# A change to a kernel

A Trainium2 kernel in Tile. Each change is traced through the code before it is run; then its result is given, and at the end why.

## The inputs

From the reference program:

~~~python
D_MODEL = 2048
BATCH = 1
SEQ = 256
DEPTH = 2
CTX_LEN = 256
GRID_W = 64
N_MOD = 6
NORM_EPS = 1e-6
NEG_INF = -1e30
ATTN_HEAD_DIM = 128
ATTN_Q_HEADS = (D_MODEL // 2) // ATTN_HEAD_DIM
ATTN_KV_HEADS = max(1, ATTN_Q_HEADS // 4)
ATTN_GROUP = ATTN_Q_HEADS // ATTN_KV_HEADS
WINDOW = 128
ATTN_BLOCK = 128
ROPE_THETA = 10000.0
GDN_HEAD_DIM = 128
GDN_HEADS = (D_MODEL // 2) // GDN_HEAD_DIM
GDN_CONV = 5
DELTA_CHUNK = 64
N_DIR = 2
FOURIER_GROUPS = 8
FOURIER_GROUP_DIM = D_MODEL // FOURIER_GROUPS
FFN_HIDDEN = -(-(8 * D_MODEL) // (3 * 256)) * 256
ATTN_W = ATTN_Q_HEADS * ATTN_HEAD_DIM
KV_W = ATTN_KV_HEADS * ATTN_HEAD_DIM
GDN_W = GDN_HEADS * GDN_HEAD_DIM
IN_SPLITS = (ATTN_W, KV_W, KV_W, 3 * GDN_W, GDN_W, N_DIR * GDN_HEADS, N_DIR * GDN_HEADS)
IN_WIDTH = sum(IN_SPLITS)
IN_OFFSETS = tuple(int(o) for o in np.cumsum(IN_SPLITS)[:-1])
MIX_WIDTH = ATTN_W + GDN_W
kernel_name = 'hybrid_swa_gdn_fourier_dit_trunk'
~~~

The reference program's inputs, by name, type and shape:

~~~text
x: float32 [1, 256, 2048]
c: float32 [1, 2048]
ctx: float32 [1, 256, 2048]
c_ctx: float32 [2048]
w_ada: float32 [2, 2048, 12288]
b_ada: float32 [2, 12288]
g_pre_mix: float32 [2, 2048]
g_post_mix: float32 [2, 2048]
g_pre_ffn: float32 [2, 2048]
g_post_ffn: float32 [2, 2048]
w_in: float32 [1, 2048, 5664]
w_conv: float32 [1, 5, 3072]
attn_sink: float32 [1, 8]
gdn_a_log: float32 [1, 2, 8]
gdn_dt_bias: float32 [1, 2, 8]
gdn_norm: float32 [1, 128]
w_out_mix: float32 [1, 2048, 2048]
w_fourier: float32 [1, 2048, 2048]
w_gate: float32 [2, 2048, 5632]
w_up: float32 [2, 2048, 5632]
w_down: float32 [2, 5632, 2048]
~~~

## The kernel

This version passes the check below. Parts that the changes do not touch are left out, as marked.

~~~python
import math
from contextlib import ExitStack
import numpy as np
import concourse.bass as bass
import concourse.tile as tile
from concourse import mybir
from concourse._compat import with_exitstack
F32 = mybir.dt.float32
F32R = mybir.dt.float32r
BF16 = mybir.dt.bfloat16
AF = mybir.ActivationFunctionType
ALU = mybir.AluOpType
AX = mybir.AxisListType
P = 128
D = 2048
KC = D // P
SEQ = 256
HID = 5632
NJ = HID // 512
JA = 6
EPS = 1e-6
HD = 128
NEG = -1.0e30
SQ = HD ** -0.5
N_PE_ADA = 18
def ada_split():
    order = []
    for k in range(KC):
        for m in range(2):
            order.append((m, k))
    pe = [(i * N_PE_ADA) // 32 != ((i + 1) * N_PE_ADA) // 32 for i in range(32)]
    return order, pe
@with_exitstack
def trunk(ctx: ExitStack, tc: tile.TileContext, a: dict, dbg=None, stop=None):
# ... lines 35 to 37 left out
    sb = ctx.enter_context(tc.tile_pool(name="sb", bufs=1))
    ps = ctx.enter_context(tc.tile_pool(name="ps", bufs=1, space=bass.MemoryType.PSUM))
    dr = ctx.enter_context(tc.tile_pool(name="dr", bufs=2, space=bass.MemoryType.DRAM))
    uid = [0]
    def T(shape, tag, bufs, dt=F32):
        uid[0] += 1
        return sb.tile(list(shape), dt, tag=tag, bufs=bufs, name=f"{tag}_{uid[0]}")
    def C(shape, name, dt=F32):
        return sb.tile(list(shape), dt, tag=name, bufs=1, name=name)
    def big(shape, dt=F32):
        return T(shape, "S16", 4, dt)
    def t4(shape, dt=F32):
        return T(shape, "T4", 3, dt)
    def kch(shape, dt=F32):
        return T(shape, "KCH", 2, dt)
    def ktok(shape, dt=F32):
        return T(shape, "KTOK", 2, dt)
    def vtok(shape, dt=F32):
        return T(shape, "VTOK", 2, dt)
    def zt(shape, dt=F32):
        return T(shape, "ZT", 2, dt)
    def at(shape, dt=F32):
        return T(shape, "A", 1, dt)
    def qch(shape, dt=F32):
        return T(shape, "QCH", 2, dt)
    def e2(shape, dt=F32):
        return T(shape, "E2", 3, dt)
    def c2(shape, dt=F32):
        return T(shape, "C2", 3, dt)
    def acc():
        uid[0] += 1
        return ps.tile([P, 512], F32, tag="acc", bufs=4, name=f"acc_{uid[0]}")
    def sm():
        uid[0] += 1
        return ps.tile([P, 512], F32, tag="sm", bufs=4, name=f"sm_{uid[0]}")
    clock = [0.0]
    def mm(out, l, r, start, stop):
        clock[0] += max(64, int(np.prod(r.shape[1:]))) * (4 if r.dtype == F32 else 1) / 2400.0
        nc.tensor.matmul(out, l, r, start=start, stop=stop)
    def col(n):
        return T([P, 8], "col", 12)[:, 0:n]
    V = nc.vector
    S = nc.scalar
    def split(hi, lo, src):
        S.activation(hi, src, AF.Copy)
        V.tensor_sub(lo, src, hi.bitcast(F32))
    rate = [0.0, 0.0]
    pool_share = [0, 0]
    def load_w(src, n=1024):
        raw = T([P, 1024], "raw", 3)
# ... lines 88 to 102 left out
    ident = C([P, P], "ident")
# ... lines 104 to 112 left out
    identb = C([P, P], "identb", BF16)
# ... lines 114 to 120 left out
    maskd = []
# ... lines 122 to 139 left out
    smallr = C([P, 3, 16], "smallr")
# ... lines 141 to 143 left out
    def bcast_cols(dst, cols):
        n = len(cols)
        for q in range(0, n, 4):
            p = sm()
            m = min(4, n - q)
            for i in range(m):
                mm(p[:, i * P:(i + 1) * P], cols[q + i].to_broadcast([P, P]), ident, True, True)
            S.activation(dst(q, m), p[:, 0:m * P], AF.Copy)
# ... lines 152 to 158 left out
    def ada_dot(w, rows, dst, junk):
        V.scalar_tensor_tensor(out=junk, in0=w, scalar=1.0, in1=rows, op0=ALU.mult,
                               op1=ALU.mult, accum_out=dst)
# ... lines 162 to 178 left out
    def bg(n):
        for _ in range(n):
            if ada_n[0] < 320:
                next(ada_it)
                ada_n[0] += 1
    def ada_until(mods):
        bg(max(0, 32 * mods - ada_n[0]))
    def rstd(ssq, n, dim):
        r = col(n)
        v = col(n)
        V.tensor_scalar(v, ssq, 1.0 / dim, EPS, ALU.mult, ALU.add)
        S.activation(r, v, AF.Sqrt)
        V.reciprocal(r, r)
        q = col(n)
        V.tensor_tensor(out=q, in0=r, in1=r, op=ALU.mult)
        V.tensor_tensor(out=q, in0=q, in1=v, op=ALU.mult)
        V.tensor_scalar(q, q, -0.5, 1.5, ALU.mult, ALU.add)
        V.tensor_tensor(out=r, in0=r, in1=q, op=ALU.mult)
        return r
# ... lines 198 to 219 left out
    def sraw():
        tag, bufs = (("raw", 3), ("araw", 2), ("OG", 2))[(0, 1, 0, 2, 0, 1, 2)[nraw[0] % 7]]
        nraw[0] += 1
        return T([P, 1024], tag, bufs)
    def mod_h(scale, shift, src, hi, lo):
        S.activation(hi, src, AF.Identity, scale=scale, bias=shift)
        tmp = T([P, 256], "K1", 3)
        V.tensor_scalar(tmp, src, scale, shift, ALU.mult, ALU.add)
        V.tensor_sub(lo, tmp, hi.bitcast(F32))
    def mm3(out, w, wsl, s, k, first, last, off):
        wh, wl = w
        o = out[:, off:off + 256]
        mm(o, wh[:, wsl], hT[s][0][:, k, :], first, False)
        mm(o, wl[:, wsl], hT[s][0][:, k, :], False, False)
        mm(o, wh[:, wsl], hT[s][1][:, k, :], False, last)
    def mm3w(out, w, wsl, k, first, last):
        mm3(out, w, wsl, 1, k, first, False, 0)
        mm3(out, w, wsl, 0, k, False, last, 256)
    p0 = [acc() for _ in range(4)]
    p0q = sm()
    pab = sm()
    ip = idd = 0
    def mod_k(k):
        for s in range(2):
            src = mc[:, 0] if s == 0 else mcc
            V.scalar_tensor_tensor(out=sc1[:, s, k:k + 1], in0=src[:, 1, k:k + 1], scalar=1.0,
                                   in1=gains[:, 0, 0, k:k + 1], op0=ALU.add, op1=ALU.mult)
            mod_h(sc1[:, s, k:k + 1], src[:, 0, k:k + 1],
                  xnT[k // 2][:, k % 2, (1 - s) * 256:(2 - s) * 256],
                  hT[s][0][:, k], hT[s][1][:, k])
    def proj_k(k):
        w = load_w(a["w_g0"][k], 800)
        for b in range(4):
            mm3w(p0[b], w, slice(b * P, (b + 1) * P), k, k == 0, k == KC - 1)
        mm3(p0q, w, slice(4 * P, 5 * P), 0, k, k == 0, False, 0)
        mm3(p0q, w, slice(5 * P, 6 * P), 0, k, False, k == KC - 1, 256)
        mm3w(pab[0:32], w, slice(6 * P, 6 * P + 32), k, k == 0, k == KC - 1)
    for i, (m, k) in enumerate(order):
        if on_pe[i]:
# ... lines 259 to 267 left out
            V.tensor_tensor(out=mcc[:, m, k:k + 1], in0=p[:, 1:2], in1=bada[:, 0, m, k:k + 1], op=ALU.add)
        else:
            for h in range(2):
                raw = sraw()
                nc.sync.dma_start(raw, a["ada_d"][idd, h])
                jk = e2([P, 1024], BF16)
                ada_dot(raw, cb[:, h], aacc[:, 0, m, k, h:h + 1], jk)
                ada_dot(raw, ccb[h], aacc[:, 1, m, k, h:h + 1], jk)
            idd += 1
            for s in range(2):
                dst = mc[:, 0, m, k:k + 1] if s == 0 else mcc[:, m, k:k + 1]
                V.scalar_tensor_tensor(out=dst, in0=aacc[:, s, m, k, 0:1], scalar=aacc[:, s, m, k, 1:2],
                                       in1=bada[:, 0, m, k:k + 1], op0=ALU.add, op1=ALU.add)
# ... lines 281 to 285 left out
    def exp_fine(x, shape):
# ... lines 287 to 289 left out
        dims = {c: v for c, v in zip("abc", shape[1:])}
        v = lambda t: t[:, 0:n].rearrange(pat, **dims) if len(shape) > 2 else t[:, 0:n]
        y, l = v(T([P, 256], "K1", 3)), v(T([P, 256], "K1", 3))
        S.activation(y, x, AF.Exp)
        V.tensor_scalar_max(l, y, 1e-30)
        S.activation(l, l, AF.Ln)
        V.tensor_tensor(out=l, in0=x, in1=l, op=ALU.subtract)
        V.tensor_scalar(l, l, -1e-3, 1e-3, ALU.max, ALU.min)
        V.scalar_tensor_tensor(out=y, in0=l, scalar=1.0, in1=y, op0=ALU.add, op1=ALU.mult)
        return y
    abT = e2([32, 512])
    S.activation(abT, pab[0:32], AF.Copy)
    pabt = sm()
    for c in range(4):
        nc.tensor.transpose(pabt[:, c * 32:(c + 1) * 32], abT[:, c * P:(c + 1) * P], ident[0:32, 0:32])
    pv = pabt[:, 0:128].rearrange("p (c k) -> p c k", c=4)
    zz = C([P, 2, 4, 16], "gz")
    V.tensor_tensor(out=zz[:, 0], in0=pv[:, :, 0:16],
                    in1=smallr[:, 0:1, :].to_broadcast([P, 4, 16]), op=ALU.add)
    V.tensor_scalar_mul(zz[:, 1], pv[:, :, 16:32], -1.0)
    za = T([P, 256], "K1", 3)[:, 0:128].rearrange("p (a b c) -> p a b c", a=2, b=4)
    V.tensor_scalar_mul(za, zz, -1.0)
    V.tensor_tensor(out=za, in0=za, in1=zz, op=ALU.min)
    za = exp_fine(za, [P, 2, 4, 16])
    S.activation(za, za, AF.Ln, bias=1.0)
    V.scalar_tensor_tensor(out=zz, in0=zz, scalar=0.0, in1=za, op0=ALU.max, op1=ALU.add)
    ea = exp_fine(smallr[:, 1, :], [P, 16])
    gg = C([P, 4, 8, 2], "gg")
    V.scalar_tensor_tensor(out=gg.rearrange("p c h d -> p c (h d)"), in0=zz[:, 0], scalar=-1.0,
# ... lines 319 to 325 left out
    for d in range(2):
        gd = T([P, 32], "gd", 2)
        V.tensor_copy(gd.rearrange("p (c h) -> p c h", c=4), gg[:, :, :, d])
        mm(pgc[:, d * 32:(d + 1) * 32], tri[:, d, :], gd, True, True)
        mm(pgc[:, 64 + d * 32:96 + d * 32], ones, gd, True, True)
        V.tensor_copy(gc[:, :, :, d], pgc[:, d * 32:(d + 1) * 32].rearrange("p (c h) -> p c h", c=4))
        V.tensor_copy(gl[:, :, :, d], pgc[:, 64 + d * 32:96 + d * 32].rearrange("p (c h) -> p c h", c=4))
    V.scalar_tensor_tensor(out=lbmg.rearrange("p c h d -> p c (h d)"), in0=zz[:, 1], scalar=-1.0,
                           in1=gc.rearrange("p c h d -> p c (h d)"), op0=ALU.mult, op1=ALU.subtract)
    S.activation(egc, gc, AF.Exp)
    S.activation(egl, gl, AF.Exp)
    def conv_silu(p, blk, dst, n):
        ca = c2([P, n, 256])
        pv = p[:, 0:n * 256].rearrange("p (s t) -> p s t", s=n)
        S.activation(ca, pv, AF.Copy, scale=wconv[:, blk, 2:3])
        for j in (0, 1, 3, 4):
            o = j - 2
            lo, hi = max(0, -o), min(256, 256 - o)
            V.scalar_tensor_tensor(out=ca[:, :, lo:hi], in0=pv[:, :, lo + o:hi + o],
                                   scalar=wconv[:, blk, j:j + 1], in1=ca[:, :, lo:hi],
                                   op0=ALU.mult, op1=ALU.add)
        S.activation(dst, ca.rearrange("p s t -> p (s t)"), AF.Silu)
    ogdn = [None, None]
    heads = {}
    def gdn_alloc(g):
        heads[g] = dict(K=kch([P, 2, 512]), Kt=ktok([P, 2, 4, HD]), Vt=vtok([P, 2, 4, HD]), Q=qch([P, 2, 256]),
                        lk=T([P, 2, 4], "lk", 2), lq=T([P, 2, 2], "lq", 2))
        return heads[g]
    def turn(dst, src, tok_mul=None):
        p = sm()
        for c in range(4):
            nc.tensor.transpose(p[:, c * P:(c + 1) * P], src[:, c * P:(c + 1) * P], ident)
        S.activation(dst.rearrange("p c d -> p (c d)"), p, AF.Copy)
    def fin_k(H, g, hh, p):
        conv_silu(p, 8 + 2 * g + hh, H["K"][:, hh], 2)
        yield 6
        turn(H["Kt"][:, hh], H["K"][:, hh])
        sq = e2([P, 4, HD])
        V.tensor_tensor(out=sq, in0=H["Kt"][:, hh], in1=H["Kt"][:, hh], op=ALU.mult)
        V.tensor_reduce(out=H["lk"][:, hh], in_=sq, op=ALU.add, axis=AX.X)
    def fin_v(H, g, hh, p):
        vc = e2([P, 512])
        conv_silu(p, 16 + 2 * g + hh, vc, 2)
        yield 6
        turn(H["Vt"][:, hh], vc)
    def fin_q(H, g, hh, p):
        conv_silu(p, 2 * g + hh, H["Q"][:, hh], 1)
        yield 5
        sq = T([P, 256], "K1", 3)
        V.tensor_tensor(out=sq, in0=H["Q"][:, hh], in1=H["Q"][:, hh], op=ALU.mult)
        yield 2
        pq = sm()
        for c in range(2):
            mm(pq[:, c:c + 1], sq[:, c * P:(c + 1) * P], ones[:, 0:1], True, True)
        V.tensor_copy(H["lq"][:, hh], pq[:, 0:2])
    todo = []
    done = set()
    def add(gen, name=None):
        todo.append([gen, clock[0], name])
    def step():
        for t in list(todo):
            if t[1] <= clock[0]:
                d = next(t[0], None)
                if d is None:
                    todo.remove(t)
                    done.add(t[2])
                else:
                    t[1] = clock[0] + d
    def drain(name=None):
        while todo and (name is None or name not in done):
            clock[0] = max(clock[0], min(t[1] for t in todo))
            step()
    def gdn_proj(g):
        if g >= 2:
            drain(f"core{g - 2}")
        H = gdn_alloc(g)
        for fin, base, n in ((fin_k, 8, 2), (fin_v, 16, 2), (fin_q, 0, 1)):
            for hh in range(2):
                p = acc()
                for hf in range(2):
                    w = load_w(a["w_gdn"][base + 2 * g + hh, hf])
                    for kk in range(8):
                        k = hf * 8 + kk
                        sl = slice(kk * P, (kk + 1) * P)
                        if n == 2:
                            mm3w(p, w, sl, k, k == 0, k == KC - 1)
                        else:
                            mm3(p, w, sl, 0, k, k == 0, k == KC - 1, 0)
                        if kk % 2 == 1:
                            step()
                add(fin(H, g, hh, p), f"fin{g}")
        add(gdn_core(g), f"core{g}")
    def bl(i, n=32):
        return slice(n * i, n * i + n)
    def gdn_core(g):
        yield 12
        while g > 0 and f"core{g - 1}" not in done:
            yield 1
        H = heads[g]
        K, Kt, Vt, Q = H["K"], H["Kt"], H["Vt"], H["Q"]
        hs = slice(2 * g, 2 * g + 2)
        gs = T([P, 128], "gsc", 2)
        off = [0]
        def sc_(*shape):
            n = int(np.prod(shape))
            v = gs[:, off[0]:off[0] + n]
            off[0] += n
            if len(shape) == 2:
                return v.rearrange("p (c h) -> p c h", c=shape[0])
            return v.rearrange("p (c h d) -> p c h d", c=shape[0], h=shape[1])
# ... lines 436 to 438 left out
        so1 = sc_(2, 2, 2)
        S.activation(lk, H["lk"].rearrange("p h c -> p c h"), AF.Ln, bias=epsc)
        S.activation(lq, H["lq"].rearrange("p h c -> p c h"), AF.Ln, bias=epsc)
        S.activation(rk, lk, AF.Exp, scale=-0.5)
        S.activation(nk, lk[:, 2:4], AF.Exp, scale=0.5)
        S.activation(rq, lq, AF.Exp, scale=-0.5)
        for d in range(2):
            V.scalar_tensor_tensor(out=R[:, :, :, d], in0=lk, scalar=-0.5, in1=gc[:, :, hs, d],
# ... lines 447 to 449 left out
        yield 3
        V.tensor_scalar_mul(rq, rq, SQ)
        V.tensor_tensor(out=so2, in0=nk, in1=rq, op=ALU.mult)
        for d in range(2):
# ... lines 454 to 456 left out
        V.tensor_tensor(out=dvs, in0=B, in1=gl[:, :, hs, :], op=ALU.add)
        S.activation(dvs, dvs, AF.Exp)
        prow = sm()
        for c in range(4):
            nc.tensor.transpose(prow[0:4, c * P:(c + 1) * P], R[:, c].rearrange("p h d -> p (h d)"), ident)
        split(rowhl[0:4], rowhl[32:36], prow[0:4, :])
        yield 3
        Z = [zt([P, 4, 2, P]) for _ in range(2)]
        Zv = [Z[d].rearrange("p c h f -> p (c h) f") for d in range(2)]
        A = at([P, 2, 2, 2, P])
        for hh in range(2):
            pg = sm()
            for c in range(4):
                cs = slice(c * P, (c + 1) * P)
                mm(pg[:, cs], K[:, hh, cs], K[:, hh, cs], True, True)
            pk = sm()
            for c in range(2):
                mm(pk[:, c * P:(c + 1) * P], K[:, hh, 256 + c * P:256 + (c + 1) * P],
                   Q[:, hh, c * P:(c + 1) * P], True, True)
            for d in range(2):
                q = hh * 2 + d
                pe = sm()
                mm(pe, selr[:, q, :], rowhl, True, False)
                for c in range(4):
                    mm(pe[:, c * P:(c + 1) * P], identb, maskd[d], False, c == 3)
                E = e2([P, 4, P])
                for c in range(4):
                    S.activation(E[:, c], pe[:, c * P:(c + 1) * P], AF.Exp, bias=B[:, c, hh, d:d + 1])
                V.tensor_tensor(out=Z[d][:, :, hh, :], in0=E, in1=pg.rearrange("p (c f) -> p c f", c=4), op=ALU.mult)
                V.tensor_tensor(out=A[:, d, hh], in0=E[:, 2:4], in1=pk[:, 0:256].rearrange("p (c f) -> p c f", c=2),
                                op=ALU.mult)
                yield 2.4
        Zc = c2([P, 2, 8, 32])
        Zd1 = T([P, 8, 32], "K1", 3)
        for b in range(4):
# ... lines 492 to 494 left out
        Y = t4([64, 32, 32])
        Yf = Y.rearrange("p r c -> p (r c)")
        nc.gpsimd.memset(Yf, 0.0)
        nc.gpsimd.memset(Yf[:, 0:1024:33], 1.0)
        yield 2.5
        dz = dr.tile([2, 8, 4, 32, 32], F32, tag="dz", name=f"dz{g}")
# ... lines 501 to 516 left out
        dy = dr.tile([2, 2, 8, 4, 32, 32], F32, tag="dy", name=f"dy{g}")
# ... lines 518 to 520 left out
        YD = t4([P, 2, 2, 8, 32])
        S.dma_start(YD.rearrange("p i d e c -> p (i d e) c"), dy.rearrange("i d e b r c -> (b r) (i d e) c"))
        yield 4.5
        Y64 = T([P, 8, 64], "Y64", 1)
        nc.gpsimd.memset(Y64, 0.0)
        pairs = [[(0, 1), (2, 3)], [(1, 0), (3, 2)]]
        pQ = sm()
        pQv = pQ[:, 0:256].rearrange("p (e f) -> p e f", e=8)
        for e in range(8):
            for d in range(2):
                for (p_, q_) in pairs[d]:
                    mm(pQv[bl(q_), e], Zv[d][bl(p_), e, bl(q_)], YD[bl(p_), 1 - d, d, e], True, True)
        Qs = T([P, 8, 32], "K1", 3)
        V.tensor_copy(Qs, pQv)
        for d in range(2):
            for b in range(4):
                S.activation(Zv[d][bl(b), :, bl(b)], YD[bl(b), d, d], AF.Copy)
                if b // 2 == d:
                    o = (b % 2) * 32
# ... lines 540 to 545 left out
        for e in range(8):
            for d in range(2):
                for i, (p_, q_) in enumerate(pairs[d]):
                    mm(pPv[bl(p_), e], Qs[bl(q_), e], YD[bl(q_), d, d, e], True, True)
                    if i == d:
                        mm(pTv[bl(q_), e], YD[bl(q_), d, d, e], Qs[bl(q_), e], True, True)
        for d in range(2):
            for i, (p_, q_) in enumerate(pairs[d]):
                S.activation(Zv[d][bl(p_), :, bl(q_)], pPv[bl(p_)], AF.Copy, scale=-1.0)
                if i == d:
                    o = (p_ % 2) * 32
# ... lines 557 to 560 left out
        for e in range(8):
            for d in range(2):
                p_, q_ = (0, 1) if d == 0 else (1, 0)
                mm(pQv[bl(q_, 64), e], Zv[d][bl(p_, 64), e, bl(q_, 64)], Y64[bl(p_, 64), e], True, True)
        Q6 = e2([P, 8, 64])
        V.tensor_copy(Q6, pQv)
        yield 2
        pP = sm()
        pPv = pP.rearrange("p (e f) -> p e f", e=8)
        for e in range(8):
            for d in range(2):
                p_, q_ = (0, 1) if d == 0 else (1, 0)
                mm(pPv[bl(p_, 64), e], Q6[bl(q_, 64), e], Zv[d][bl(q_, 64), e, bl(q_, 64)], True, True)
        for d in range(2):
            p_, q_ = (0, 1) if d == 0 else (1, 0)
            S.activation(Zv[d][bl(p_, 64), :, bl(q_, 64)], pPv[bl(p_, 64)], AF.Copy, scale=-1.0)
        yield 2
        if ogdn[0] is None:
            for t in range(2):
                ogdn[t] = T([P, 8, HD], "OG", 2)
        seqs = [(0, 1, 2, 3), (1, 0, 3, 2)]
        chains = [(hh * 2 + d, hh, d) for hh in range(2) for d in range(2)]
        St = T([P, 4, HD], "St", 1)
        for t in range(4):
            if t > 0:
                r = T([P, 4, HD], "rw", 2)
                pks = sm()
                for q, hh, d in chains:
                    c = seqs[d][t]
                    mm(pks[:, bl(q, P)], K[:, hh, bl(c, P)], St[:, q], True, True)
                for q, hh, d in chains:
                    c = seqs[d][t]
                    V.scalar_tensor_tensor(out=r[:, q], in0=pks[:, bl(q, P)], scalar=ner[:, c, hh, d:d + 1],
                                           in1=Vt[:, hh, c], op0=ALU.mult, op1=ALU.add)
                yield 2
            pw = sm()
            for q, hh, d in chains:
                c = seqs[d][t]
                mm(pw[:, bl(q, P)], Z[d][:, c, hh, :], r[:, q] if t > 0 else Vt[:, hh, c], True, True)
            if t < 3:
                dv = T([P, 4, HD], "rw", 2)
                for q, hh, d in chains:
                    c = seqs[d][t]
                    S.activation(dv[:, q], pw[:, bl(q, P)], AF.Copy, scale=dvs[:, c, hh, d:d + 1])
            if t >= 2:
                w = e2([P, 4, HD])
                S.activation(w.rearrange("p q f -> p (q f)"), pw, AF.Copy)
                pqs = sm()
                for q, hh, d in chains:
                    mm(pqs[:, bl(q, P)], Q[:, hh, bl(seqs[d][t] - 2, P)], St[:, q], True, True)
            yield 2
            if t < 3:
                pS = sm()
                for q, hh, d in chains:
                    mm(pS[:, bl(q, P)], Kt[:, hh, seqs[d][t]], dv[:, q], True, True)
                for q, hh, d in chains:
                    c = seqs[d][t]
                    if t == 0:
                        V.tensor_copy(St[:, q], pS[:, bl(q, P)])
                    else:
                        V.scalar_tensor_tensor(out=St[:, q], in0=St[:, q], scalar=egl[:, c, 2 * g + hh, d:d + 1],
                                               in1=pS[:, bl(q, P)], op0=ALU.mult, op1=ALU.add)
            if t >= 2:
                paw = sm()
                for q, hh, d in chains:
                    mm(paw[:, bl(q, P)], A[:, d, hh, seqs[d][t] - 2], w[:, q], True, True)
                for q, hh, d in chains:
                    c = seqs[d][t] - 2
                    o = ogdn[c][:, 2 * g + hh]
                    if t == 2:
                        S.activation(o, pqs[:, bl(q, P)], AF.Copy, scale=so1[:, c, hh, d:d + 1])
                    else:
                        V.scalar_tensor_tensor(out=o, in0=pqs[:, bl(q, P)], scalar=so1[:, c, hh, d:d + 1], in1=o,
                                               op0=ALU.mult, op1=ALU.add)
                    V.scalar_tensor_tensor(out=o, in0=paw[:, bl(q, P)], scalar=so2[:, c, hh:hh + 1], in1=o,
                                           op0=ALU.mult, op1=ALU.add)
            yield 2
    def proj(warr, npair, lhs, ntile):
        out = [acc() for _ in range(ntile)]
        for kp in range(npair):
            wh, wl = load_w(warr[kp])
            for kk in range(2):
                k = 2 * kp + kk
                sl = slice(kk * 512, (kk + 1) * 512)
                for t in range(ntile):
                    h, l = lhs(k, t)
                    mm(out[t], h, wh[:, sl], k == 0, False)
                    mm(out[t], h, wl[:, sl], False, False)
                    mm(out[t], l, wh[:, sl], False, k == 2 * npair - 1)
                step()
        return out
    def lhs_x(k, t):
        return tuple(hT[0][i][:, k, t * P:(t + 1) * P] for i in range(2))
    def lhs_kv(k, t):
        s, u = (1, t) if t < 2 else (0, t - 2)
        return tuple(hT[s][i][:, k, u * P:(u + 1) * P] for i in range(2))
    rope = C([P, 2, 3, 64], "rope")
    nc.gpsimd.dma_start(rope, a["k_rope"])
    def do_rope(dst, src, nh, t):
        sv = src.rearrange("p (h f) -> p h f", f=64)
        dv_ = dst.rearrange("p (h f) -> p h f", f=64)
        tmp = e2([P, nh * 2, 64])
        V.tensor_tensor(out=dv_, in0=sv, in1=rope[:, t, 0:1, :].to_broadcast([P, nh * 2, 64]), op=ALU.mult)
        V.tensor_tensor(out=tmp[:, 0::2], in0=sv[:, 1::2], in1=rope[:, t, 1:2, :].to_broadcast([P, nh, 64]), op=ALU.mult)
        V.tensor_tensor(out=tmp[:, 1::2], in0=sv[:, 0::2], in1=rope[:, t, 2:3, :].to_broadcast([P, nh, 64]), op=ALU.mult)
        V.tensor_tensor(out=dv_, in0=dv_, in1=tmp, op=ALU.add)
    dq = dr.tile([2, P, 4, 256], F32, tag="dq", name="dq", bufs=1)
    dk = dr.tile([P, 2, 4, P], F32, tag="dk", name="dk", bufs=1)
    dvv = dr.tile([P, 4, 256], F32, tag="dv", name="dvv", bufs=1)
    dzs = dr.tile([2, 2, P, 512], F32, tag="dzs", name="dzs", bufs=1)
    def fin_kv(pkv):
        for c in range(4):
            kr = c2([P, 512])
            if c < 2:
                S.activation(kr[:, 0:256], pkv[c][:, 0:256], AF.Copy)
            else:
                do_rope(kr[:, 0:256], pkv[c][:, 0:256], 2, c - 2)
            S.activation(kr[:, 256:512], pkv[c][:, 256:512], AF.Copy)
            nc.gpsimd.dma_start(dvv[:, c], kr[:, 256:512])
            yield 2
            p = sm()
            for h in range(2):
                nc.tensor.transpose(p[:, h * P:(h + 1) * P], kr[:, h * P:(h + 1) * P], ident)
            ks = T([P, 2, P], "K1", 3)
            V.tensor_copy(ks.rearrange("p h f -> p (h f)"), p[:, 0:256])
            nc.gpsimd.dma_start(dk[:, :, c], ks)
    def fin_qr(kv, pq_):
        for t in range(2):
            qr = c2([P, 512])
            do_rope(qr, pq_[t], 4, t)
            yield 4
            p = sm()
            for h in range(4):
                nc.tensor.transpose(p[:, h * P:(h + 1) * P], qr[:, h * P:(h + 1) * P], ident)
            qs = c2([P, 4, P])
            S.activation(qs.rearrange("p h f -> p (h f)"), p, AF.Copy)
            nc.gpsimd.dma_start(dq[kv][:, :, t * P:(t + 1) * P], qs)
    def fin_z(hf, pz):
        for t in range(2):
            zs = c2([P, 512])
            S.activation(zs, pz[t], AF.Silu)
            nc.gpsimd.dma_start(dzs[hf, t], zs)
        yield 1
    def attend_all():
        kTc = kch([P, 2, 512])
        nc.gpsimd.dma_start(kTc, dk.rearrange("p h c f -> p h (c f)"))
        Vk = vtok([P, 4, 256])
        nc.gpsimd.dma_start(Vk, dvv)
        for kv in range(2):
            for hp in range(2):
                qT = qch([P, 2, 256])
                nc.gpsimd.dma_start(qT, dq[kv][:, hp * 2:hp * 2 + 2])
                yield 3
                for i in range(2):
                    h = kv * 4 + hp * 2 + i
                    po = sm()
                    for t in range(2):
                        pscore = sm()
                        mm(pscore, qT[:, i, t * P:(t + 1) * P], kTc[:, kv, :], True, False)
                        c = 3 - t
                        mm(pscore[:, c * P:(c + 1) * P], identb, maskd[1 - t], False, True)
                        st = col(4)
                        V.tensor_reduce(out=st[:, 0:1], in_=pscore, op=ALU.max, axis=AX.X)
                        V.tensor_scalar(st[:, 0:1], st[:, 0:1], SQ, smallr[:, 2, h:h + 1], ALU.mult, ALU.max)
                        V.tensor_scalar_mul(st[:, 1:2], st[:, 0:1], -1.0)
                        pr = c2([P, 512])
                        S.activation(pr, pscore, AF.Exp, scale=SQ, bias=st[:, 1:2], accum_out=st[:, 2:3])
                        S.activation(st[:, 3:4], smallr[:, 2, h:h + 1], AF.Exp, bias=st[:, 1:2])
                        V.tensor_tensor(out=st[:, 2:3], in0=st[:, 2:3], in1=st[:, 3:4], op=ALU.add)
                        V.reciprocal(st[:, 2:3], st[:, 2:3])
                        S.activation(pr, pr, AF.Copy, scale=st[:, 2:3])
                        yield 3.5
                        p = sm()
                        for c in range(4):
                            nc.tensor.transpose(p[:, c * P:(c + 1) * P], pr[:, c * P:(c + 1) * P], ident)
                        PT = c2([P, 4, P])
                        S.activation(PT.rearrange("p c f -> p (c f)"), p, AF.Copy)
                        yield 1
                        for c in range(4):
                            mm(po[:, t * P:(t + 1) * P], Vk[:, c, kv * P:(kv + 1) * P], PT[:, c, :], c == 0, c == 3)
                    S.activation(mrg[0][:, h], po[:, 0:256], AF.Copy)
                    V.tensor_sub(mrg[1][:, h], po[:, 0:256], mrg[0][:, h].bitcast(F32))
    H = gdn_alloc(0)
    for hh in range(2):
        add(fin_k(H, 0, hh, p0[hh]))
    for hh in range(2):
        add(fin_v(H, 0, hh, p0[2 + hh]))
    for hh in range(2):
        add(fin_q(H, 0, hh, p0q[:, hh * 256:(hh + 1) * 256]))
    add(gdn_core(0), "core0")
    rate[0] = 1.0
    pool_share[0] = 0.5
    add(fin_kv(proj(a["w_att"][0], 8, lhs_kv, 4)))
    gdn_proj(1)
    add(fin_qr(0, proj(a["w_att"][1], 8, lhs_x, 2)))
    gdn_proj(2)
    add(fin_qr(1, proj(a["w_att"][2], 8, lhs_x, 2)))
    gdn_proj(3)
    mrg = [big([P, KC, SEQ], F32R) for _ in range(2)]
    def attend_later():
        while "core2" not in done:
            yield 1
        yield from attend_all()
    add(attend_later())
    for hf in range(2):
        add(fin_z(hf, proj(a["w_att"][3 + hf], 8, lhs_x, 2)))
    drain()
    for hf in range(2):
        zs = ktok([P, 2, 4, HD])
        sz = col(8)
        for t in range(2):
            nc.gpsimd.dma_start(zs[:, t].rearrange("p h f -> p (h f)"), dzs[hf, t])
            o = ogdn[t][:, hf * 4:hf * 4 + 4]
            sq = e2([P, 4, HD])
            V.tensor_tensor(out=sq, in0=o, in1=o, op=ALU.mult)
            V.tensor_reduce(out=sz[:, t * 4:t * 4 + 4], in_=sq, op=ALU.add, axis=AX.X)
        rz = rstd(sz, 8, HD)
        for t in range(2):
            for h in range(4):
                V.scalar_tensor_tensor(out=zs[:, t, h], in0=ogdn[t][:, hf * 4 + h], scalar=rz[:, t * 4 + h:t * 4 + h + 1],
                                       in1=zs[:, t, h], op0=ALU.mult, op1=ALU.mult)
        for hp in range(2):
            p = sm()
            for i in range(2):
                for t in range(2):
                    nc.tensor.transpose(p[:, i * 256 + t * P:i * 256 + t * P + P], zs[:, t, hp * 2 + i], ident)
            h = 8 + hf * 4 + hp * 2
            hi = mrg[0][:, h:h + 2].rearrange("p h f -> p (h f)")
            lo = mrg[1][:, h:h + 2].rearrange("p h f -> p (h f)")
            S.activation(hi, p, AF.Copy, scale=gnorm)
            tmp = e2([P, 512])
            V.tensor_scalar_mul(tmp, p, gnorm)
            V.tensor_sub(lo, tmp, hi.bitcast(F32))
    dbg("mrg", mrg[0].bitcast(F32))
    if stop == "mrg":
        return
    def make_row(gate, gain):
        gcol = T([P, KC], "gcol", 1)
        V.tensor_tensor(out=gcol, in0=gate, in1=gain, op=ALU.mult)
        rows = [T([P, 1024], "OG", 2) for _ in range(2)]
        bcast_cols(lambda q, m: rows[q // 8][:, (q % 8) * P:(q % 8 + m) * P], [gcol[:, k:k + 1] for k in range(KC)])
        return rows
    def evac_y(pt, y, ssy, n, add, rows):
        for t in range(2):
            dst = y[:, t, n * 512:(n + 1) * 512]
            if ssy is None:
                S.activation(dst, pt[t], AF.Copy)
                continue
            src = pt[t]
            if add:
                V.tensor_tensor(out=dst, in0=pt[t], in1=dst, op=ALU.add)
                src = dst
            S.activation(T([P, 512], "K1", 3, BF16), src, AF.Square, accum_out=ssy[:, t, n:n + 1])
            V.tensor_tensor(out=dst, in0=src, in1=rows[n // 2][:, (n % 2) * 512:(n % 2) * 512 + 512], op=ALU.mult)
    def post_norm(x, y, ssy, sq=None, emit=None):
        for t in range(2):
            s1 = col(1)
            V.tensor_reduce(out=s1, in_=ssy[:, t], op=ALU.add, axis=AX.X)
            r = rstd(s1, 1, D)
            for h in range(2):
                sl = slice(h * 1024, (h + 1) * 1024)
                V.scalar_tensor_tensor(out=x[:, t, sl], in0=y[:, t, sl], scalar=r, in1=x[:, t, sl],
                                       op0=ALU.mult, op1=ALU.add)
                if sq is not None:
                    S.activation(y[:, t, sl], x[:, t, sl], AF.Square, accum_out=sq[:, t, h:h + 1])
                if emit is not None:
                    emit(t, sl)
    def pre_norm(x, s4, l, m, gain):
        sc = T([P, KC], "psc", 1)
        V.scalar_tensor_tensor(out=sc, in0=mc[:, l, m + 1], scalar=1.0, in1=gain, op0=ALU.add, op1=ALU.mult)
        hi, lo = big([P, KC, SEQ], F32R), big([P, KC, SEQ], F32R)
        dg = T([P, 2, P], "K1", 3)
        for t in range(2):
            s1 = col(1)
            V.tensor_reduce(out=s1, in_=s4[:, t], op=ALU.add, axis=AX.X)
            r = rstd(s1, 1, D)
            V.tensor_scalar_mul(dg[:, t], ident, r)
        for k2 in range(KC // 2):
            p = sm()
            for i in range(2):
                for t in range(2):
                    k = k2 * 2 + i
                    mm(p[:, i * 256 + t * P:i * 256 + t * P + P], x[:, t, k * P:(k + 1) * P], dg[:, t], True, True)
            for i in range(2):
                k = k2 * 2 + i
                mod_h(sc[:, k:k + 1], mc[:, l, m, k:k + 1], p[:, i * 256:(i + 1) * 256], hi[:, k], lo[:, k])
        return hi, lo
    def ffn(l, x, s4, y, rows_of):
        hi, lo = pre_norm(x, s4, l, 3, gains[:, 2, l])
        hsl = lambda k, t: (hi[:, k, t * P:(t + 1) * P], lo[:, k, t * P:(t + 1) * P])
        ssy = T([P, 2, 4], "ssy", 2)
        tags = [t4, t4, t4, at, kch, kch, ktok, ktok, vtok, vtok, zt, zt]
        def fin_hid(sg, pu, hh, hl):
            hv = [c2([P, 512]) for t in range(2)]
            for t in range(2):
                V.tensor_tensor(out=hv[t], in0=sg[t], in1=pu[t], op=ALU.mult)
            yield 3
            for t in range(2):
                p = sm()
                for i in range(4):
                    nc.tensor.transpose(p[:, i * P:(i + 1) * P], hv[t][:, i * P:(i + 1) * P], ident)
                pv = p.rearrange("p (i f) -> p i f", i=4)
                S.activation(hh[:, :, t * P:(t + 1) * P], pv, AF.Copy)
                V.tensor_sub(hl[:, :, t * P:(t + 1) * P], pv, hh[:, :, t * P:(t + 1) * P].bitcast(F32))
        rows = None
        for part in range(2):
            js = list(range(JA)) if part == 0 else list(range(JA, NJ))
            hid = []
            for ji, j in enumerate(js):
                pg = proj(a["w_gu"][l, j, 0], 8, hsl, 2)
                sg = []
                for t in range(2):
                    g_ = e2([P, 512])
                    S.activation(g_, pg[t], AF.Silu)
                    sg.append(g_)
# ... lines 876 to 878 left out
            def lhs_h(k, t):
                return tuple(hid[k // 4][i][:, k % 4, t * P:(t + 1) * P] for i in range(2))
            if part == 1:
                rows = rows_of()
            for n in range(4):
                k0 = 0 if part == 0 else 2 * JA
                pd = proj(a["w_dn"][l, n, k0:k0 + 2 * len(js)], 2 * len(js), lhs_h, 2)
                evac_y(pd, y, ssy if part else None, n, part == 1, rows)
        return ssy
    ada_until(1)
# ... lines 889 to 895 left out
    for n in range(4):
        lhs_m = lambda k, t: tuple(mrg[i][:, k, t * P:(t + 1) * P] for i in range(2))
        evac_y(proj(a["w_out"][n], 8, lhs_m, 2), yb, ssy, n, False, rows)
    ada_until(3)
    post_norm(xr, yb, ssy, s4)
# ... lines 901 to 903 left out
    def rows_0():
        ada_until(4)
        return make_row(mc[:, 0, 5], gains[:, 3, 0])
    rate[0] = 0.5
    pool_share[0] = 0.0
    ssy = ffn(0, xr, s4, yb, rows_0)
    ada_until(6)
# ... lines 911 to 913 left out
    if stop == "x2":
        return
    rate[0] = 1.0
    hi, lo = pre_norm(xr, s4, 1, 0, gains[:, 0, 1])
    dft = []
    og = lambda shape, dt: T(shape, "OG", 2, dt)
    for f, n in ((og, 516), (og, 516), (e2, 512), (e2, 512), (c2, 512), (c2, 512)):
        dft.append(f([P, n], F32R))
    raw = T([P, 1024], "raw", 3)
    nc.sync.dma_start(raw[:, 0:516], a["k_dft_d"].rearrange("p k n -> p (k n)"))
    split(dft[0], dft[1], raw[:, 0:516])
    for i in range(2):
        raw = T([P, 1024], "raw", 3)
        nc.sync.dma_start(raw[:, 0:512], a["k_dft_l"][:, i].rearrange("p k n -> p (k n)"))
        split(dft[2 + 2 * i], dft[3 + 2 * i], raw[:, 0:512])
    ndl = [T([P, 512], "rw", 2, F32R) for _ in range(2)]
    for i in range(2):
        V.tensor_scalar_mul(ndl[i], dft[4 + i].bitcast(F32), -1.0)
    DD = [t.rearrange("p (k n) -> p k n", k=2) for t in dft[0:2]]
    CL = [t.rearrange("p (k n) -> p k n", k=2) for t in dft[2:4]]
    SL = [t.rearrange("p (k n) -> p k n", k=2) for t in dft[4:6]]
    NS = [t.rearrange("p (k n) -> p k n", k=2) for t in ndl]
# ... lines 936 to 938 left out
    for g2 in range(4):
        yh = (t4, t4, kch, kch)[g2]([P, 4, SEQ], F32R)
        yl = (t4, at, vtok, vtok)[g2]([P, 4, SEQ], F32R)
        yt.append((yh, yl))
        for gi in range(2):
            g = g2 * 2 + gi
            ab_h, ab_l = ktok([P, 2, 258], F32R), zt([P, 2, 258], F32R)
            for t in range(2):
                p = sm()
                i = 0
                for kc in range(2):
                    for x_, y_ in three:
                        mm(p[:, 0:258], hh_[x_][:, 2 * g + kc, t * P:(t + 1) * P], DD[y_][:, kc, :], i == 0, i == 5)
                        i += 1
                split(ab_h[:, t], ab_l[:, t], p[:, 0:258])
            ab = (ab_h, ab_l)
            p = sm()
            for st_ in range(2):
                i = 0
                for t in range(2):
                    for off, mat in ((0, CL), (129, NS if st_ == 0 else SL)):
                        for x_, y_ in three:
                            mm(p[:, st_ * 256:(st_ + 1) * 256], ab[x_][:, t, off + st_:off + st_ + P], mat[y_][:, t, :],
                               i == 0, i == 11)
                            i += 1
            split(yh[:, 2 * gi:2 * gi + 2].rearrange("p h f -> p (h f)"),
                  yl[:, 2 * gi:2 * gi + 2].rearrange("p h f -> p (h f)"), p)
    ada_until(7)
# ... lines 967 to 969 left out
    for n in range(4):
        lhs_f = lambda k, t: tuple(yt[k // 4][i][:, k % 4, t * P:(t + 1) * P] for i in range(2))
        evac_y(proj(a["w_four"][n], 8, lhs_f, 2), yb, ssy, n, False, rows)
    ada_until(9)
    post_norm(xr, yb, ssy, s4)
# ... lines 975 to 977 left out
    def rows_1():
        ada_until(10)
        return make_row(mc[:, 1, 5], gains[:, 3, 1])
    rate[0] = 0.3
    ssy = ffn(1, xr, s4, yb, rows_1)
    post_norm(xr, yb, ssy, emit=lambda t, sl: nc.sync.dma_start(a["out"][t][:, sl], xr[:, t, sl]))
def consts():
# ... lines 985 to 996 left out
    cols = np.tile(np.arange(64), SEQ // 64)
# ... lines 998 to 1004 left out
    C_, S_ = np.cos(ph), np.sin(ph)
# ... lines 1006 to 1014 left out
def prep(inp):
# ... lines 1016 to 1029 left out
    for (m, k), f in zip(order, on_pe):
        blk = wa[0, :, m, k, :]
        if f:
            pl.append(blk.reshape(2, 8, P, P).transpose(0, 2, 1, 3).reshape(2, P, 1024))
        else:
            dl.append(blk.T.reshape(P, 2, 1024).transpose(1, 0, 2))
    o["ada_p"] = c(np.stack(pl, 0))
    for l in range(2):
        for m in range(2 if l == 0 else 0, 6):
            for k in range(KC):
                dl.append(wa[l, :, m, k, :].T.reshape(P, 2, 1024).transpose(1, 0, 2))
# ... lines 1041 to 1051 left out
    sink = np.concatenate([g["attn_sink"].reshape(8), np.zeros(8, np.float32)])
    o["smallr"] = c(np.stack([g["gdn_dt_bias"][0].T.reshape(16), g["gdn_a_log"][0].T.reshape(16), sink], 0))
    o["gnorm"] = c(g["gdn_norm"].reshape(P, 1))
    def nk(wm, nn):
        kk = wm.shape[0] // 256
        return c(wm.reshape(kk, 2, P, nn, 512).transpose(3, 0, 2, 1, 4).reshape(nn, kk, P, 1024))
# ... lines 1058 to 1064 left out
_INS = ['x', 'c', 'ctx', 'c_ctx', 'w_ada', 'b_ada', 'g_pre_mix', 'g_post_mix', 'g_pre_ffn', 'g_post_ffn',
        'w_in', 'w_conv', 'attn_sink', 'gdn_a_log', 'gdn_dt_bias', 'gdn_norm', 'w_out_mix', 'w_fourier',
        'w_gate', 'w_up', 'w_down']
def kernel(**inputs):
    import concourse.bacc as _bacc
    from concourse.bass_utils import run_bass_kernel_spmd as _run
    arrays = prep({n: inputs[n] for n in _INS})
    nc = _bacc.Bacc("TRN2", target_bir_lowering=False, num_devices=1)
    a = {}
    for n, v in arrays.items():
        a[n] = nc.dram_tensor(f"in_{n}", v.shape, mybir.dt.from_np(v.dtype), kind="ExternalInput").ap()
    a["out"] = nc.dram_tensor("out", (2, P, D), F32, kind="ExternalOutput").ap()
# ... lines 1077 to 1081 left out
~~~

## The check

Each version is built for the chip and then run in the instruction-level simulator with its race detector on. The run must end, and the outputs must be finite and agree with the reference within bounds. A version can fail by a data race, a semaphore race, a deadlock, NaN or inf, wrong values, a read of memory that it has not written, or a refusal by the build. The simulator fills memory that was never written with NaN and refuses most reads of bytes that still belong to an earlier tile. Tile gives a tile its slot at its first write; tiles of one tag take their slots in the order in which the code first writes them, while other ready work may be reordered; a deadlock over slots is found when the kernel is built.

## Change 1, to the kernel above

~~~diff
--- before.py
+++ after.py
@@ -701,45 +701,41 @@
             S.activation(zs, pz[t], AF.Silu)
             nc.gpsimd.dma_start(dzs[hf, t], zs)
         yield 1
-    def attend_all():
-        kTc = kch([P, 2, 512])
-        nc.gpsimd.dma_start(kTc, dk.rearrange("p h c f -> p h (c f)"))
-        Vk = vtok([P, 4, 256])
-        nc.gpsimd.dma_start(Vk, dvv)
-        for kv in range(2):
-            for hp in range(2):
-                qT = qch([P, 2, 256])
-                nc.gpsimd.dma_start(qT, dq[kv][:, hp * 2:hp * 2 + 2])
-                yield 3
-                for i in range(2):
-                    h = kv * 4 + hp * 2 + i
-                    po = sm()
-                    for t in range(2):
-                        pscore = sm()
-                        mm(pscore, qT[:, i, t * P:(t + 1) * P], kTc[:, kv, :], True, False)
-                        c = 3 - t
-                        mm(pscore[:, c * P:(c + 1) * P], identb, maskd[1 - t], False, True)
-                        st = col(4)
-                        V.tensor_reduce(out=st[:, 0:1], in_=pscore, op=ALU.max, axis=AX.X)
-                        V.tensor_scalar(st[:, 0:1], st[:, 0:1], SQ, smallr[:, 2, h:h + 1], ALU.mult, ALU.max)
-                        V.tensor_scalar_mul(st[:, 1:2], st[:, 0:1], -1.0)
-                        pr = c2([P, 512])
-                        S.activation(pr, pscore, AF.Exp, scale=SQ, bias=st[:, 1:2], accum_out=st[:, 2:3])
-                        S.activation(st[:, 3:4], smallr[:, 2, h:h + 1], AF.Exp, bias=st[:, 1:2])
-                        V.tensor_tensor(out=st[:, 2:3], in0=st[:, 2:3], in1=st[:, 3:4], op=ALU.add)
-                        V.reciprocal(st[:, 2:3], st[:, 2:3])
-                        S.activation(pr, pr, AF.Copy, scale=st[:, 2:3])
-                        yield 3.5
-                        p = sm()
-                        for c in range(4):
-                            nc.tensor.transpose(p[:, c * P:(c + 1) * P], pr[:, c * P:(c + 1) * P], ident)
-                        PT = c2([P, 4, P])
-                        S.activation(PT.rearrange("p c f -> p (c f)"), p, AF.Copy)
-                        yield 1
-                        for c in range(4):
-                            mm(po[:, t * P:(t + 1) * P], Vk[:, c, kv * P:(kv + 1) * P], PT[:, c, :], c == 0, c == 3)
-                    S.activation(mrg[0][:, h], po[:, 0:256], AF.Copy)
-                    V.tensor_sub(mrg[1][:, h], po[:, 0:256], mrg[0][:, h].bitcast(F32))
+    att = {}
+    def attend(kv):
+        for hp in range(2):
+            qT = qch([P, 2, 256])
+            nc.gpsimd.dma_start(qT, dq[kv][:, hp * 2:hp * 2 + 2])
+            yield 3
+            for i in range(2):
+                h = kv * 4 + hp * 2 + i
+                po = sm()
+                for t in range(2):
+                    pscore = sm()
+                    mm(pscore, qT[:, i, t * P:(t + 1) * P], att["kT"][:, kv, :], True, False)
+                    c = 3 - t
+                    mm(pscore[:, c * P:(c + 1) * P], identb, maskd[1 - t], False, True)
+                    st = col(4)
+                    V.tensor_reduce(out=st[:, 0:1], in_=pscore, op=ALU.max, axis=AX.X)
+                    V.tensor_scalar(st[:, 0:1], st[:, 0:1], SQ, smallr[:, 2, h:h + 1], ALU.mult, ALU.max)
+                    V.tensor_scalar_mul(st[:, 1:2], st[:, 0:1], -1.0)
+                    pr = c2([P, 512])
+                    S.activation(pr, pscore, AF.Exp, scale=SQ, bias=st[:, 1:2], accum_out=st[:, 2:3])
+                    S.activation(st[:, 3:4], smallr[:, 2, h:h + 1], AF.Exp, bias=st[:, 1:2])
+                    V.tensor_tensor(out=st[:, 2:3], in0=st[:, 2:3], in1=st[:, 3:4], op=ALU.add)
+                    V.reciprocal(st[:, 2:3], st[:, 2:3])
+                    S.activation(pr, pr, AF.Copy, scale=st[:, 2:3])
+                    yield 3.5
+                    p = sm()
+                    for c in range(4):
+                        nc.tensor.transpose(p[:, c * P:(c + 1) * P], pr[:, c * P:(c + 1) * P], ident)
+                    PT = e2([P, 4, P])
+                    S.activation(PT.rearrange("p c f -> p (c f)"), p, AF.Copy)
+                    yield 1
+                    for c in range(4):
+                        mm(po[:, t * P:(t + 1) * P], att["V"][:, c, kv * P:(kv + 1) * P], PT[:, c, :], c == 0, c == 3)
+                S.activation(mrg[0][:, h], po[:, 0:256], AF.Copy)
+                V.tensor_sub(mrg[1][:, h], po[:, 0:256], mrg[0][:, h].bitcast(F32))
     H = gdn_alloc(0)
     for hh in range(2):
         add(fin_k(H, 0, hh, p0[hh]))
@@ -748,8 +744,8 @@
     for hh in range(2):
         add(fin_q(H, 0, hh, p0q[:, hh * 256:(hh + 1) * 256]))
     add(gdn_core(0), "core0")
-    rate[0] = 1.0
-    pool_share[0] = 0.5
+    rate[0] = 0.75
+    pool_share[0] = 1.0
     add(fin_kv(proj(a["w_att"][0], 8, lhs_kv, 4)))
     gdn_proj(1)
     add(fin_qr(0, proj(a["w_att"][1], 8, lhs_x, 2)))
@@ -757,11 +753,17 @@
     add(fin_qr(1, proj(a["w_att"][2], 8, lhs_x, 2)))
     gdn_proj(3)
     mrg = [big([P, KC, SEQ], F32R) for _ in range(2)]
-    def attend_later():
+    def attend_later(kv):
         while "core2" not in done:
             yield 1
-        yield from attend_all()
-    add(attend_later())
+        if not att:
+            att["kT"] = kch([P, 2, 512])
+            nc.gpsimd.dma_start(att["kT"], dk.rearrange("p h c f -> p h (c f)"))
+            att["V"] = vtok([P, 4, 256])
+            nc.gpsimd.dma_start(att["V"], dvv)
+        yield from attend(kv)
+    for kv in range(2):
+        add(attend_later(kv))
     for hf in range(2):
         add(fin_z(hf, proj(a["w_att"][3 + hf], 8, lhs_x, 2)))
     drain()
~~~

### Trace

1. The hunks in order.
 - Hunk 1: `attend_all()` becomes `attend(kv)`. It touches QCH (`qch`, 2 slots), `sm` (4 PSUM banks), `col`, C2 and E2. `PT` moves from C2 to E2. kT and V are read through the dictionary `att`.
 - Hunk 2: `rate[0]` goes from 1.0 to 0.75 and `pool_share[0]` from 0.5 to 1.0.
 - Hunk 3: `attend_later(kv)` fills `att` once (one KCH tile, one VTOK tile). Two generators are added where one was before.

2. Names and writers of `att`. Is `att["kT"]` read before it is written? Generator kv=0 stands first in `todo`. Both poll `"core2" not in done`, and whichever passes first runs `if not att:` through both DMA starts with no yield in between. The second finds a full dictionary. The sources `dk` and `dvv` are written in `fin_kv`, added long before. Shapes [P,2,512] and [P,4,256] match the old ones. This closes.

3. KCH and VTOK. At that point K and Vt of group 2 have had their last use, because core2 is done, and group 3 holds one slot of each. `att["kT"]` and `att["V"]` take the other slot. That makes two of two, with no further request before `drain()` ends: the next `ktok` is after it, on another tag. This closes too.

4. QCH, 2 slots. Which tiles are first written, and in what order? `gdn_alloc(g)` makes `Q=qch([P, 2, 256])`, first written by `fin_q` through `conv_silu(..., H["Q"][:, hh], 1)`.
 - Q of group 2 is written in group 2's fin_q and last read in core2 at t=3: `mm(pqs[...], Q[:, hh, ...], St[:, q])`.
 - Q of group 3 is first written by `fin_q(H, 3, 0, p)`, added inside `gdn_proj(3)`, hence ahead of the attention generators in `todo`. It is last read in core3 at t=3.
 - qT(kv=0,hp=0) comes next, through `nc.gpsimd.dma_start(qT, dq[kv]...)`, and takes the slot of Q2.
 - qT(kv=1,hp=0) follows. It needs a third slot unless Q3 or qT(0,0) has been released.

5. Does the second generator reach its qT while both are live? After core2 is done, attend(0) issues its DMA and does `yield 3`. attend(1) stands next in `todo`, was added at the same `clock[0]` and polls with the same `yield 1`, so it follows in the same pass or one close by. attend(0), hp=0, runs through i=0,1 and t=0,1, each with `yield 3.5` and `yield 1`: 3 + 4*4.5 = 21 units. attend(1) writes its qT far earlier. In code order the live QCH tiles are Q3 and qT(0,0), and the request is the third.

6. Could Q3 be released first? core3 begins with `yield 12`, then `while g > 0 and f"core{g - 1}" not in done`. So it too starts no earlier than the end of core2, and it has at least 3+3+4*2.4+2.5+4.5+2+2 units plus 22 in the t loop ahead of it. Its last read of Q is near the end. So Q3 is live throughout attend(1)'s first trip.

7. Late release of a slot is only a stall if the holder can finish. Can qT(0,0) be finished while the DMA into qT(1,0) waits? Follow the `sm` tag, whose tiles are first written in code order:
 - attend(0) at +3: pscore_a, reads qT(0,0).
 - attend(1) at about +3: pscore_b, from `mm(pscore, qT[:, i, ...], att["kT"][:, kv, :], True, False)`. It reads qT(1,0) and so waits for that DMA.
 - attend(0) at +6.5: `p = sm()`, first written by a transpose. It must come after pscore_b in tag order.
 - attend(0) at +7.5: the t=1 pscore, which again reads qT(0,0).
 The last read of qT(0,0) is the t=1 score of i=1, several `sm` tiles behind pscore_b. The cycle is: DMA qT(1,0) waits for the release of qT(0,0); that release waits for later pscore tiles of attend(0); those stand behind pscore_b in tag order; pscore_b waits for qT(1,0).

8. The other exit, Q3: core3's reads of Q go into `pk` and `pqs`, also `sm` tiles. The `pqs` tiles at t=2,3 are first written after pscore_b in code order, since core3 has over 30 units to go at that point. That way is shut by the same tile. In the old code one generator held one qT at a time, and its next qT followed the last read of the previous one, so Q3 plus one qT filled two slots without a cycle.

9. PSUM as a second place. `po` is first written by `mm(po[...], ..., c == 0, c == 3)` at t=0 and stays live across the t=1 yields. Two generators in phase hold two. core3 holds `pg` and `pk` across the `yield 2.4` between d=0 and d=1. Together that is 4 of 4, and a pe or pscore would be the fifth. Whether the windows meet depends on the clock, so this is a possible second cycle, not needed for the first.

10. E2 and C2. `PT` in E2 lives over `yield 1`; two of them and core3's `w` make 3 of 3. C2 carries pr twice over `yield 3.5`, and `Zc` beside them. The lines that read Zc last are left out, so no count is settled there.

11. `rate` and `pool_share` steer `load_w` and the background work, whose lines are left out; the printed lines show no fault in them. `PT` in E2 has the same [P,4,P] F32 size as other E2 tiles, so space does not grow. Accumulation in `po`: t=0 closes its group before t=1 opens, in disjoint columns, so the bits cleared by the second start do no harm.

12. Weighing. The QCH cycle follows from the yield structure on every schedule: three tiles with overlapping lives on two slots, with the releases placed behind the waiting tile in `sm` order. The PSUM overlap is possible and comes later. Forecast: the build finds a deadlock over slots.

Verdict before the run: it deadlocks (chance of passing: 4 in 100).

### Result

The version deadlocked.

~~~text
DeadlockException: Deadlock detected!
Tile whi_1185_7482 (needed by I-7484, InstActivation from kernel.py::91) is waiting for a slot of tag 'whi' of pool 'sb' (bufs=2); all of that tag's slots are held by whi_1178_7443, whi_1181_7461.
Tile QCH_967_6419 (needed by I-6420, InstDMACopy from kernel.py::708) is waiting for a slot of tag 'QCH' of pool 'sb' (bufs=2); all of that tag's slots are held by QCH_737_4907, QCH_966_6417.
Tile KTOK_1153_7359 (needed by I-7361, InstDMACopy from kernel.py::774) is waiting for a slot of tag 'KTOK' of pool 'sb' (bufs=2); all of that tag's slots are held by KTOK_1142_7313, KTOK_735_4905.
Tile raw_1195_7540 (needed by I-7541, InstDMACopy from kernel.py::88) is waiting for a slot of tag 'raw' of pool 'sb' (bufs=3); all of that tag's slots are held by raw_1184_7480, raw_1188_7501, raw_1192_7522.
Tile gcol_2296_13021 (needed by I-13022, InstTensorTensor from kernel.py::801) is waiting for a slot of tag 'gcol' of pool 'sb' (bufs=1); all of that tag's slots are held by gcol_1165_7408.
Tile psc_2473_13923 (needed by I-13924, InstTensorScalarPtr from kernel.py::832) is waiting for a slot of tag 'psc' of pool 'sb' (bufs=1); all of that tag's slots are held by psc_1335_8201.
If the tiles on a line above must be live at the same time, raise bufs= for their tag or give some of them another tag.
  line 1079, in kernel: with tile.TileContext(nc) as tc:
~~~

## Trying a fix

Steps 4 to 8 found it: QCH_967 is attend(1)'s first qT, and its two holders are QCH_737 (group 3's Q) and QCH_966 (attend(0)'s first qT). The repair gives kv=1 the KTOK slot that group 2's Kt leaves, and cures step 9's possible PSUM overlap by evacuating `po` per t.

~~~diff
--- before.py
+++ after.py
@@ -705,10 +705,9 @@
     def attend(kv):
         for hp in range(2):
-            qT = qch([P, 2, 256])
+            qT = (qch, ktok)[kv]([P, 2, 256])
             nc.gpsimd.dma_start(qT, dq[kv][:, hp * 2:hp * 2 + 2])
             yield 3
             for i in range(2):
                 h = kv * 4 + hp * 2 + i
-                po = sm()
                 for t in range(2):
                     pscore = sm()
@@ -733,8 +732,10 @@
                     S.activation(PT.rearrange("p c f -> p (c f)"), p, AF.Copy)
                     yield 1
+                    po = sm()
+                    ts = slice(t * P, (t + 1) * P)
                     for c in range(4):
-                        mm(po[:, t * P:(t + 1) * P], att["V"][:, c, kv * P:(kv + 1) * P], PT[:, c, :], c == 0, c == 3)
-                S.activation(mrg[0][:, h], po[:, 0:256], AF.Copy)
-                V.tensor_sub(mrg[1][:, h], po[:, 0:256], mrg[0][:, h].bitcast(F32))
+                        mm(po[:, ts], att["V"][:, c, kv * P:(kv + 1) * P], PT[:, c, :], c == 0, c == 3)
+                    S.activation(mrg[0][:, h, ts], po[:, ts], AF.Copy)
+                    V.tensor_sub(mrg[1][:, h, ts], po[:, ts], mrg[0][:, h, ts].bitcast(F32))
     H = gdn_alloc(0)
     for hh in range(2):
~~~

QCH then holds Q of group 3 and one qT, KTOK holds Kt of group 3 and one qT; each next qT follows its predecessor's last read. The smaller tile fits a KTOK slot, so space does not grow. No attention PSUM tile crosses a yield, leaving two banks beside `pg` and `pk`. Remaining risks are C2, with two `pr`, `Zc` and `zs`, E2 with two `PT` and `w`, and the left-out background work. Their holders likely release, so a pass is favoured. Chance of passing: 82 in 100.

The patched version passed the check.

The run confirms that the patched version builds and computes right values in the simulator; it was not run on a chip. The patch cures the slot cycle for the check and keeps both generators side by side. It gives up the one evacuation of `po` per head for two. The `po` hunk was not tested alone, so its need is not proven. The forecast's release of C2, E2 and background tiles guessed in part at left-out lines.

## Why change 1 failed

The deciding rule is the stated one: tiles of one tag are first written in code order, so a tile cannot be freed by a reader whose own `sm` tile stands behind one that waits for the blocked DMA. Before the change one generator took one `qT` at a time. Each next one followed the last read of the one before, so group 3's Q and one `qT` fitted QCH's two slots.

On a chip. The build stops while the instructions are being ordered, so no program exists and nothing reaches a chip.

The trace in hindsight. The forecast was right. Steps 5 to 8 decided it and hold: a third QCH request beside group 3's Q and `qT(0,0)`, with the releases behind `pscore_b` in `sm` order. Step 9's possible PSUM cycle (two `po` beside `pg` and `pk`, 4 of 4) was not run as a separate fault, and the message has no `sm` line. The patched version no longer has it, since `po = sm()` follows `yield 1` and is evacuated before the next yield. In it E2 and C2 keep their counts and the build found no deadlock; step 10's C2 count and step 11 on `rate` and `pool_share` rested on left-out lines.

To carry over. When one generator that takes a rotating tile before a yield is split into two that run side by side, count the live tiles of that tag together with those of the other generators still running. Then check whether each holder's last reader waits for the blocked tile's user, directly or through another tag's first-write order, here that of `sm`.
